# A change to a kernel

A Trainium2 kernel in Tile. Each change is traced through the code before it is run; then its result is given, and at the end why.

## The inputs

From the reference program:

~~~python
D_MODEL = 1024
BATCH = 1
SEQ = 256
DEPTH = 2
GDN_HEADS = 4
GDN_DK = 128
GDN_DV = 128
CONV_WIDTH = 4
GDN_CHUNK = 64
ATT_HEADS = 4
ATT_DH = 128
IDX_HEADS = 4
IDX_DH = 64
TOPK_MAX = 256
Q_BLOCK = 128
GLA_HEADS = 4
GLA_DK = D_MODEL // 2 // GLA_HEADS
GLA_DV = D_MODEL // GLA_HEADS
GLA_RANK = 16
GLA_TAU = 16.0
GLA_CHUNK = 64
N_GROUPS = 4
EXPERTS_PER_GROUP = 8
N_EXPERTS = N_GROUPS * EXPERTS_PER_GROUP
TOP_K_EXPERTS = 2
D_EXPERT = 512
MOE_BLOCK = 128
ROPE_THETA = 10000.0
EPS = 1e-6
GDN_QK = GDN_HEADS * GDN_DK
GDN_V = GDN_HEADS * GDN_DV
ATT_W = ATT_HEADS * ATT_DH
EVEN_SPLITS = [GDN_QK, GDN_QK, GDN_V, GDN_V, GDN_HEADS, GDN_HEADS,
               ATT_W, ATT_W, ATT_W, IDX_HEADS * IDX_DH, IDX_DH, IDX_HEADS]
EVEN_IN = int(sum(EVEN_SPLITS))
EVEN_MIX = GDN_V + ATT_W
ODD_SPLITS = [GLA_HEADS * GLA_DK, GLA_HEADS * GLA_DK, GLA_HEADS * GLA_DV,
              GLA_HEADS * GLA_DV, GLA_RANK]
ODD_IN = int(sum(ODD_SPLITS))
ODD_MIX = GLA_HEADS * GLA_DV
def setup_inputs(seed=0):
    out = dict(first_inputs(seed))
    for name, value in second_inputs(seed + 1).items():
        if name != "x":
            out[name + "_2"] = value
    return out
def setup_inputs(seed=0):
    import zlib
    import numpy as np
    out = dict(_drawn_inputs(seed))
    spreads = {}
    factors = {'norm_mix': 2.814,
     'gdn_dt_bias': 8.0,
     'gdn_out_norm': 6.363,
     'gla_b_gate2': 3.718,
     'gla_out_norm': 8.0,
     'router_group_b': 8.0,
     'router_exp_b': 5.638,
     'b_gate_2': 8.0,
     'b_forget_2': 64.0,
     'mla_q_norm_2': 8.0,
     'mla_kv_norm_2': 8.0,
     'conv_b_2': 5.904,
     'conv_ln_g_2': 7.117,
     'conv_ln_b_2': 8.0,
     'b_router_group_2': 8.0,
     'b_router_expert_2': 7.271}
    for name, (base, spread) in spreads.items():
        noise = np.random.default_rng([zlib.crc32(name.encode()), seed]).standard_normal(out[name].shape)
        drawn = base * np.exp(spread * noise) if base else spread * noise
        out[name] = jnp.asarray(drawn.astype(out[name].dtype))
    for name, factor in factors.items():
        out[name] = (out[name] * factor).astype(out[name].dtype)
    return out
~~~

## The kernel

This version passes the check below. Parts that the changes do not touch are left out, as marked.

~~~python
import math
from contextlib import ExitStack, nullcontext
import numpy as np
import concourse.bass as bass
import concourse.tile as tile
from concourse import mybir
import concourse._compat as _compat
def _quiet(msg, *args, **kwargs):
    pass
_compat.warn_once_per_call_stack = _quiet
_compat.log.warn_once_per_call_stack = _quiet
F32 = mybir.dt.float32
F32R = mybir.dt.float32r
I32 = mybir.dt.int32
# ... lines 15 to 22 left out
BIG = 1.0e30
ORDER = (0, 3, 1, 2)
def _offsets(sizes):
    o, r = 0, {}
    for name, n in sizes:
# ... lines 28 to 37 stand in the diff
        self.cp = ctx.enter_context(tc.tile_pool(name="const", bufs=1))
        self.ring = ctx.enter_context(tc.tile_pool(name="ring", bufs=slots))
        self.rings = [self.ring] * slots
        self.loaded, self.ordered = None, False
    def pool(self, ctx, name, bufs=1, space=None):
        kw = {"space": space} if space is not None else {}
        return ctx.enter_context(self.tc.tile_pool(name=name, bufs=bufs, reuse_waits="tile", **kw))
    def more(self, ctx, slots, name):
        pool = self.pool(ctx, name, bufs=slots) if slots else None
        self.rings = self.rings + [pool] * slots
        return pool
    def less(self, pool):
        self.rings = [r for r in self.rings if r is not pool]
    def constants(self, ctx):
        nc, cp = self.nc, self.cp
        tp = self.pool(ctx, "scratch")
        it = tp.tile([128, 128], I32, name="it")
# ... lines 55 to 57 left out
        self.id = cp.tile([128, 128], F32, name="ident")
        nc.vector.tensor_scalar(self.id, d, 0.0, None, op0=ALU.is_equal)
        self.le = cp.tile([128, 128], F32, name="le")
        nc.vector.tensor_scalar(self.le, d, 0.0, None, op0=ALU.is_ge)
        self.lt = cp.tile([128, 128], F32, name="lt")
# ... lines 63 to 112 stand in the diff
            self.nc.vector.memset(t, value)
            self.made[value] = t
        return self.made[value]
    def table(self, after, name="natural_log_exp_and_others"):
# ... lines 117 to 121 left out
    def slot(self, src, shape):
        n = int(np.prod(shape[1:]))
# ... lines 124 to 126 left out
        for i in range(parts):
            v = self.scratch()[:, :m]
            with self.tc.issue_after(self.loaded) if self.loaded is not None else nullcontext():
# ... lines 130 to 134 left out
class Blocks:
    def __init__(self, views, shape):
        self.views, self.shape, self.per = views, shape, shape[1] // len(views)
# ... lines 138 to 142 left out
    c.nc.scalar.activation(l, x, AF.Ln, bias=c.col(eps), scale=scale)
    return c.nc.scalar.activation(out, l, AF.Exp, scale=-0.5)
def rms(c, p, x, xn, eps, name, table=False):
# ... lines 146 to 156 left out
def layernorm(c, p, x, eps, name, g=None, b=None):
# ... lines 158 to 176 left out
def turn(c, p, ps, src, n, out, scale=None, shift=None, hi=None, lo=None, tag=None, dg=None):
# ... lines 178 to 182 left out
        q3 = q.rearrange("p (a b) -> p a b", b=256)
# ... lines 184 to 211 left out
def operands(c, p, ps, src, scale=None, shift=None, dg=None):
# ... lines 213 to 220 left out
def mm3(c, wp, qs, x, w, apart=False):
# ... lines 222 to 231 left out
    late = []
# ... lines 233 to 244 left out
def project(c, wp, ps, x, src, n, evac, nk=8, apart=False):
    w = c.slot(src, [128, nk, n])
    qs = [ps.tile([128, 512], F32, name="pj", tag="pj", bufs=c.npj) for t in range(2)]
# ... lines 248 to 267 left out
    qs = [ps.tile([128, 512], F32, name="pj", tag="pj", bufs=c.npj) for i in range(2)]
# ... lines 269 to 273 left out
def rows(c, dg, ps, col, out, tag=None):
# ... lines 275 to 277 left out
    tag = tag or ("mm", c.nmm)
# ... lines 279 to 285 stand in the diff
    nc.sync.dma_start(pi, c.a[pos_name])
    room = p.tile([128, 512], F32, name="rope", tag="h")
    pf, fr = room[:, 0:2], room[:, 2:2 + n]
    nc.vector.tensor_copy(pf, pi)
    nc.sync.dma_start(fr, c.a["freq_" + pos_name][0:1, :].to_broadcast([128, n]))
    an = room[:, 100:100 + 2 * n].rearrange("p (a b) -> p a b", b=n)
    for t in range(2):
        nc.vector.tensor_scalar(an[:, t], fr, pf[:, t:t + 1], None, op0=ALU.mult)
    k = room[:, 300:300 + 2 * n].rearrange("p (a b) -> p a b", b=n)
    magic = 1.5 * 2.0 ** 23
    nc.vector.tensor_scalar(k, an, 1.0 / (2.0 * math.pi), magic, op0=ALU.mult, op1=ALU.add)
    nc.vector.tensor_scalar(k, k, -magic, None, op0=ALU.add)
    c1 = 6.28125
    c2 = math.floor((2.0 * math.pi - c1) * 2.0 ** 21) / 2.0 ** 21
    c3 = 2.0 * math.pi - c1 - c2
# ... lines 301 to 308 stand in the diff
    nc.vector.tensor_scalar(cs, cs, -2.0, 1.0, op0=ALU.mult, op1=ALU.add)
    o = 0
    for d in dims:
        out.append((cs[:, :, o:o + d], sn[:, :, o:o + d]))
        o += d
def rope(c, p, x, out, cs, tag="h"):
    nc = c.nc
    h, f = x.shape[2], x.shape[3] // 2
    co = cs[0][:, :, None, :].to_broadcast([128, 2, h, f])
    si = cs[1][:, :, None, :].to_broadcast([128, 2, h, f])
# ... lines 319 to 323 left out
    t = p.tile([128, 2, h, f], F32, name="rot", tag=tag)
# ... lines 325 to 337 stand in the diff
def ada(c, p, ps, l, j0, n):
    nc = c.nc
    bank = []
    def step(j):
        def f():
# ... lines 343 to 346 left out
            for k in range(8):
                g = k % 4
                nc.tensor.matmul(q[32 * g:32 * g + 32, :], c.cond[:, k, 31 - j:63 - j], w[:, k, :],
                                 start=j == 0 and k < 4, stop=j == n - 1 and k >= 4, skip_group_check=True)
            if j == n - 1:
                ev = p.tile([128, 512], F32, name="adev", tag="h")
                nc.scalar.activation(ev, q, AF.Copy)
                q = ps.tile([128, 512], F32, name="mm", tag="mm", bufs=c.nmm)
                for i in range(4):
                    nc.tensor.matmul(q[:, i * n:(i + 1) * n], ev[:, i * 128:(i + 1) * 128], c.sel[:, :n],
                                     start=True, stop=True)
                o = 4 * j0
                b = c.vec("ada_b")[:, l * 48 + o:l * 48 + o + 4 * n]
                nc.vector.tensor_add(c.mod[:, l, o:o + 4 * n].rearrange("p (j i) -> p i j", i=4),
# ... lines 361 to 364 left out
def gain_of(c, p, l, which, norm, name):
    g = p.tile([128, 8], F32, name=name)
# ... lines 367 to 377 stand in the diff
        q = ps.tile([128, 512], F32, name="mm", tag="mm", bufs=c.nmm)
        for k in range(8):
            nc.tensor.matmul(q[0:1, 0:36], shift[:, k:k + 1], wr[:, k], start=k == 0, stop=k == 7)
        if centred:
            for k in range(8):
# ... lines 383 to 389 stand in the diff
        nc.vector.tensor_copy(self.base[:, :n], q[:, :n])
        self.q = None
        if centred:
            self.st = p.tile([128, 2, 2, 6], F32, name="hst")
        else:
            self.st = p.tile([128, 2, 2], F32, name="hss")
    def half(self, t, hf):
        c, nc, p, ps = self.c, self.c.nc, self.p, self.ps
        x = c.x[:, t, hf * 512:hf * 512 + 512]
        if self.q is None:
            self.q = ps.tile([128, 512], F32, name="mm", tag="mm", bufs=c.nmm)
            self.first = True
# ... lines 402 to 404 left out
        if self.centred:
# ... lines 406 to 439 left out
def router(c, p, ps, L):
# ... lines 441 to 446 left out
    key = p.tile([128, 2, 1], F32, name="rkey")
# ... lines 448 to 472 left out
    def rest():
        ge = p.tile([128, 2, 4], F32, name="rge")
# ... lines 475 to 498 left out
def overfull(c, sp, tok, scale, shift, out, w, pos, n, nf, w1_of, w2_of, gate, room, hT):
    nc, tc = c.nc, c.tc
    o1, o2 = room[0][:, 0:1024].rearrange("p (a b) -> p a b", b=128), room[0][:, 1024:2048]
    hd, tm = room[1][:, 0:256], room[1][:, 256:768]
# ... lines 503 to 544 left out
def moe(c, ctx, scale, shift, w13, w2, nf, spare, centred, residual, end):
# ... lines 546 to 654 left out
        pr["ws"] = p.tile([128, 1], F32, name="ws", bufs=2)
        for i in range(2):
            nc.vector.tensor_copy(pr["ws"][64 * i:64 * i + 64], q[64 * i:64 * i + 64, 256 + i:257 + i])
    for pair in range(E // 2):
# ... lines 659 to 670 left out
        if last:
            room, hT, keep = [c.scratch(), c.scratch()], c.scratch(), c.scratch()
# ... lines 673 to 720 left out
def even_mixer(c, xo, p, ps, between):
    nc = c.nc
    H = 4
# ... lines 724 to 726 left out
        return ps.tile([128, 512], F32, name="mm", tag="mm", bufs=c.nmm)
    def trq():
        return ps.tile([128, 512], F32, name="tr", tag="tr", bufs=c.ntr)
# ... lines 730 to 741 left out
    def conv(name, i, xc):
        a = u([128, H, S], "a" + name)
        cw = c.vec("conv_w")
        for h in range(H):
            ch = 4 * i + h
            nc.scalar.activation(a[:, h], xc[:, h], AF.Copy, scale=cw[:, 4 * ch + 3:4 * ch + 4])
            for j in range(3):
                d = 3 - j
                nc.vector.scalar_tensor_tensor(a[:, h, d:], xc[:, h, :S - d], cw[:, 4 * ch + j:4 * ch + j + 1],
                                               a[:, h, d:], op0=ALU.mult, op1=ALU.add)
        act[name] = a
        return nc.scalar.activation(a, a, AF.Silu)
    def l2(name, scale):
# ... lines 755 to 758 left out
        for h in range(0, H, 2):
            q = mmq()
            nc.tensor.matmul(q, c.ones, sq[:, h:h + 2, :].rearrange("p a b -> p (a b)"), start=True, stop=True)
            nc.scalar.activation(r[:, h:h + 2, :].rearrange("p a b -> p (a b)"), q, AF.Ln, bias=c.col(1e-6))
        exp = nc.scalar.activation(r, r, AF.Exp, scale=-0.5, bias=c.col(math.log(scale)))
# ... lines 764 to 784 stand in the diff
    gf = g.rearrange("p a b -> p (a b)")
    nc.tensor.matmul(q[:, 0:8], c.le, gf, start=True, stop=True)
# ... lines 787 to 790 left out
    nc.scalar.activation(egc, gc[:, 1], AF.Exp)
    ekd = p.tile([128, H], F32, name="ekd")
    nc.vector.tensor_sub(ekd, q[:, 8:12], gc[:, 0])
    nc.scalar.activation(ekd, ekd, AF.Exp)
    dns, dts = u([128, 2, H, 128], "dn"), u([128, 2, H, 128], "dt")
    for t in range(2):
        q = mmq()
        for h in range(H):
            nc.tensor.matmul(q[:, h * 128:(h + 1) * 128], g[:, t, h:h + 1].to_broadcast([128, 128]), c.le,
                             start=True, stop=True)
        dn, dt = dns[:, t], dts[:, t]
        for h in range(H):
            x = q[:, h * 128:(h + 1) * 128]
            nc.vector.tensor_scalar(dn[:, h], x, gc[:, t, h:h + 1], 0.0, op0=ALU.subtract, op1=ALU.max)
# ... lines 805 to 811 stand in the diff
    bias = [p.tile([128, 256], F32, name=f"sc{t}") for t in range(2)]
    def scores():
        wi = p.tile([128, 2, 4], F32, name="wi")
        iT, it = u([128, 3, 256], "iT"), u([128, 2, 6, 64], "it")
        rope(c, p, ix[:, :, 0:320].rearrange("p t (h f) -> p t h f", f=64), it[:, :, 0:5], c.rope_i)
        nc.vector.tensor_copy(it[:, :, 5], it[:, :, 4])
        nc.vector.tensor_scalar(wi, ix[:, :, 320:324], 1.0 / 16.0, None, op0=ALU.mult)
# ... lines 819 to 823 left out
        for t in range(2):
            n, sc = 128 * (t + 1), bias[t]
            for h in range(4):
# ... lines 827 to 831 left out
                if h == 0:
                    nc.vector.tensor_scalar(sc[:, :n], re[:, :n], wi[:, t, 0:1], None, op0=ALU.mult)
# ... lines 834 to 840 stand in the diff
            m8 = p.tile([128, 8], F32, name="m8", bufs=2)
            nc.vector.max(m8, sc[:, :n])
# ... lines 843 to 849 stand in the diff
        rope(c, p, r4(src), r4(r), c.rope_a)
# ... lines 851 to 882 left out
    for t in range(2):
        at = attention(t)
# ... lines 885 to 890 left out
    Ls, Us, Ts, AT = [u([128, 2, H, 128], n) for n in ("lt", "U", "T", "at")]
    for t in range(2):
        cols = slice(t * 128, (t + 1) * 128)
        dn, dt = dns[:, t], dts[:, t]
        q = mmq()
        for h in range(H):
            nc.tensor.matmul(q[:, h * 128:(h + 1) * 128], kT[:, h, cols], kT[:, h, cols], start=True, stop=True)
        l = u([128, H, 128], "l", tag="h")
        for h in range(H):
            nc.vector.scalar_tensor_tensor(l[:, h], q[:, h * 128:(h + 1) * 128], beta[:, t, h:h + 1], dn[:, h],
                                           op0=ALU.mult, op1=ALU.mult)
        q = mmq()
        for h in range(H):
            nc.tensor.matmul(q[:, h * 128:(h + 1) * 128], kT[:, h, cols], qT[:, h, cols], start=True, stop=True)
# ... lines 905 to 908 left out
        lt = Ls[:, t]
# ... lines 910 to 925 stand in the diff
            p1 = u([128, H, 128], "p1", tag="h")
# ... lines 927 to 951 left out
    def four(lhs, rhs, first=True, last=True, q=None):
# ... lines 953 to 956 left out
    def v4(q):
# ... lines 958 to 970 left out
    be = p.tile([128, H], F32, name="be")
    nc.vector.tensor_mul(be, beta[:, 1], egc)
    nc.vector.tensor_tensor(r1, v4(q), be[:, :, None].to_broadcast([128, H, 128]), ALU.mult)
# ... lines 974 to 976 left out
    nc.vector.tensor_copy(u1, v4(q))
    step()
    q = four(lambda h: qT[:, h, 128:256], lambda h: s1[:, h])
    nc.vector.tensor_tensor(o[:, 1], v4(q), egc[:, :, None].to_broadcast([128, H, 128]), ALU.mult)
    q = four(lambda h: AT[:, 1, h], lambda h: u1[:, h])
    nc.vector.tensor_add(o[:, 1], o[:, 1], v4(q))
# ... lines 983 to 985 left out
    nc.vector.tensor_reduce(ss, sq, AX.X, ALU.add)
    rs = p.tile([128, 2, H], F32, name="ors")
# ... lines 988 to 994 stand in the diff
def softmax_attention(c, p, ps, out, n, heads, scale, qk, bias, v, dv):
    nc = c.nc
    e = p.tile([128, heads, 256], F32, name="att", tag="u")
    for h in range(0, heads, 2):
        q = ps.tile([128, 512], F32, name="mm", tag="mm", bufs=c.nmm)
        for j in range(2):
            a, b = qk(h + j)
            nc.tensor.matmul(q[:, j * 256:j * 256 + n], a, b, start=True, stop=True)
        for j in range(2):
            x = q[:, j * 256:j * 256 + n]
            nc.vector.scalar_tensor_tensor(e[:, h + j, :n], x, scale, bias[:, :n], op0=ALU.mult, op1=ALU.add)
# ... lines 1006 to 1009 left out
    for h in range(heads):
        nc.scalar.activation(e[:, h, :n], e[:, h, :n], AF.Exp, bias=mx[:, h:h + 1], accum_out=sm[:, h:h + 1])
# ... lines 1012 to 1022 left out
    q = ps.tile([128, 512], F32, name="mm", tag="mm", bufs=c.nmm)
# ... lines 1024 to 1028 left out
def gla_mixer(c, xo, p, ps):
    nc = c.nc
    H = 4
    def u(shape, name, dt=F32, tag="u"):
        return p.tile(shape, dt, name=name, tag=tag)
    def mmq():
# ... lines 1035 to 1040 stand in the diff
    wh, wl = [p.tile([128, 512], F32R, name=n, tag="ws")[:, :128] for n in ("wh", "wl")]
    nc.scalar.activation(wh, w, AF.Copy)
# ... lines 1043 to 1064 left out
        q3 = q.rearrange("p (a b) -> p a b", b=256)
# ... lines 1066 to 1070 left out
    qk = []
# ... lines 1072 to 1077 left out
    at = [u([128, H, 128], "att", tag="h") for t in range(2)]
# ... lines 1079 to 1084 left out
    for t in range(2):
        v = pairs(kT, qT, t)
        nc.vector.tensor_mul(at[t], v, c.id[:, None, :].to_broadcast([128, H, 128]))
# ... lines 1088 to 1090 left out
    for lv in range(7):
        m = 1 << lv
# ... lines 1093 to 1099 left out
        nc.scalar.activation(e, e, AF.Exp)
        v4 = lambda x: x.rearrange("p h (b s m) -> p (h b) s m", s=2, m=m)
        ke, qe = sides[lv % 2]
        nc.vector.tensor_mul(v4(ke)[:, :, 0], v4(kT)[:, :, 0], e4[:, :, 0])
# ... lines 1104 to 1110 stand in the diff
    for h in range(H):
        nc.vector.tensor_scalar(kd[:, h], b[:, h, 0:128], bl[:, h:h + 1], None, op0=ALU.subtract)
    nc.scalar.activation(kd, kd, AF.Exp, scale=-1.0)
# ... lines 1114 to 1120 left out
    nc.scalar.activation(qg, b[:, :, 128:256], AF.Exp)
# ... lines 1122 to 1125 left out
    rt, silus = [u([128, 2, 512], f"rt{i}") for i in range(2)], []
    for i in range(2):
# ... lines 1128 to 1134 stand in the diff
        q = mmq()
        for j in range(2):
# ... lines 1137 to 1141 left out
    for i in range(2):
        o = os_[i]
        for t in range(2):
            q = mmq()
            for j in range(2):
                h = 2 * i + j
                d = q[:, j * 256:(j + 1) * 256]
                nc.tensor.matmul(d, at[t][:, h], v[i][:, t, j * 256:(j + 1) * 256], start=True, stop=t == 0)
# ... lines 1150 to 1156 left out
        nc.vector.tensor_reduce(ss, sq, AX.X, ALU.add)
        rs = p.tile([128, 4], F32, name="ors", bufs=2)
        rsqrt(c, p, rs, ss, 1.0 / 256, 1e-6, "or")
        nc.vector.tensor_tensor(o4, o4, rs[:, :, None].to_broadcast([128, 4, 256]), ALU.mult)
# ... lines 1161 to 1167 stand in the diff
    if e is None:
        e = p.tile([128, H, n], F32, name="att", tag="u" if t else "h")
    for i in range(0, H, 2):
        q = ps.tile([128, 512], F32, name="mm", tag="mm", bufs=c.nmm)
        q3 = q.rearrange("p (a b) -> p a b", b=256)[:, :, :n]
        for j in range(2):
            qk(PAIRED[i + j], q3[:, j])
        d = e[:, i:i + 2]
        if masked:
            nc.vector.scalar_tensor_tensor(d, q3, scale, d, op0=ALU.mult, op1=ALU.subtract)
        else:
# ... lines 1179 to 1185 stand in the diff
    for i in range(H):
        nc.scalar.activation(e[:, i], e[:, i], AF.Exp, bias=mx[:, i:i + 1], accum_out=sm[:, i:i + 1])
    rc = p.tile([128, H], F32, name="arc", bufs=2)
    nc.vector.reciprocal(rc, sm)
    eT = p.tile([128, t + 1, H, 128], F32, name="attT", tag="u" if t else "h")
    for s in range(t + 1):
        q = ps.tile([128, 512], F32, name="tr", tag="tr", bufs=c.ntr)
        for i in range(H):
            nc.tensor.transpose(q[:, i * 128:(i + 1) * 128], e[:, i, s * 128:(s + 1) * 128], c.id)
        nc.scalar.activation(eT[:, s].rearrange("p a b -> p (a b)"), q, AF.Copy)
    q = ps.tile([128, 512], F32, name="mm", tag="mm", bufs=c.nmm)
    for i in range(H):
        for s in range(t + 1):
            nc.tensor.matmul(q[:, i * 64:(i + 1) * 64], eT[:, s, i], v(s, PAIRED[i]), start=s == 0, stop=s == t)
    o4 = out.rearrange("p (b a) f -> p a b f", b=2)
    nc.vector.tensor_tensor(o4, q[:, :256].rearrange("p (a b f) -> p a b f", a=2, b=2),
                            rc.rearrange("p (a b) -> p a b", b=2)[:, :, :, None].to_broadcast([128, 2, 2, 64]), ALU.mult)
def branch_mixer(c, l, xo, p, ps, evac_out):
    nc = c.nc
    H = 4
# ... lines 1206 to 1209 left out
        return ps.tile([128, 512], F32, name="mm", tag="mm", bufs=c.nmm)
    def trq():
        return ps.tile([128, 512], F32, name="tr", tag="tr", bufs=c.ntr)
    def half(h):
        return slice(64 * (h % 2), 64 * (h % 2) + 64)
# ... lines 1215 to 1225 stand in the diff
    rms(c, p, m0[:, :, 0:256], [cq[:, t, 0:256] for t in range(2)], 1e-5, "mq")
    rms(c, p, m0[:, :, 256:384], [cq[:, t, 256:384] for t in range(2)], 1e-5, "mk")
    cT = u([128, 3, 256], "cT")
    turn(c, p, ps, lambda t, k: cq[:, t, k * 128:(k + 1) * 128], 3, cT, c.vec("mla_norm")[:, 3 * l:3 * l + 3])
# ... lines 1230 to 1234 left out
    q3 = q.rearrange("p (a b) -> p a b", b=256)
# ... lines 1236 to 1240 left out
    q3 = q.rearrange("p (a b) -> p a b", b=256)
# ... lines 1242 to 1246 left out
    vm = p.tile([128, 2, H, 64], F32, name="vm", tag="s2")
    q = mmq()
    q3 = q.rearrange("p (t h f) -> p t h f", t=4, f=32)
# ... lines 1250 to 1259 left out
    nc.scalar.activation(vm.rearrange("p t h f -> p (t h f)"), q, AF.Copy)
# ... lines 1261 to 1263 left out
        q3 = q.rearrange("p (a b) -> p a b", b=256)
# ... lines 1265 to 1269 left out
    for t in range(2):
        def mla(h, d, t=t):
            n, r = 128 * (t + 1), slice(64 * (h % 2), 64 * (h % 2) + 32)
# ... lines 1273 to 1279 stand in the diff
    project(c, p, ps, xo, a["wi"][l, 2], 512, to(c, vv))
    v4 = vv.rearrange("p t (i h f) -> p t i h f", i=2, f=64)
    lf = p.tile([128, 2, H], F32, name="lf")
    nc.scalar.activation(lf, lg, AF.Abs)
    nc.scalar.activation(lf, lf, AF.Exp, scale=-1.0)
    nc.scalar.activation(lf, lf, AF.Ln, bias=c.col(1.0))
    nc.vector.scalar_tensor_tensor(f2(lf), f2(lg), 0.0, f2(lf), op0=ALU.min, op1=ALU.subtract)
    q = mmq()
    nc.tensor.matmul(q[:, 0:4], c.le, lf[:, 0], start=True, stop=True)
    nc.tensor.matmul(q[:, 4:8], c.le, lf[:, 1], start=True, stop=False)
# ... lines 1290 to 1292 left out
    ef = [u([128, H, 128], "att", tag="h"), u([128, H, 256], "att")]
    for i in range(0, H, 2):
        q = mmq()
        q3 = q.rearrange("p (a b) -> p a b", b=256)
        for j in range(2):
            x = [lf[:, t, PAIRED[i + j]:PAIRED[i + j] + 1].to_broadcast([128, 128]) for t in range(2)]
            nc.tensor.matmul(q3[:, j, 0:128], x[0], c.le, start=True, stop=True)
            nc.tensor.matmul(q3[:, j, 128:256], x[0], c.ones, start=True, stop=False)
            nc.tensor.matmul(q3[:, j, 128:256], x[1], c.le, start=False, stop=True)
# ... lines 1302 to 1315 stand in the diff
    sqT, skT = [[x[half(h), h // 2] for h in PAIRED] for x in st]
    ls = [u([128, H, 256], "ls0"), u([128, H, 128], "ls1", tag="h")]
    at = [u([128, H, 256], "at0"), u([128, H, 128], "at1", tag="h")]
    for s in range(2):
        n = 256 - 128 * s
        tmp = u([128, H, n], "lst", tag="u" if s == 0 else "h")
        for h in range(0, H, 2):
# ... lines 1323 to 1329 left out
            nc.vector.tensor_scalar(ls[s][:, h:h + 2], x, -1.0, 0.0, op0=ALU.mult, op1=ALU.min)
        nc.scalar.activation(tmp, tmp, AF.Exp, scale=-1.0)
        nc.scalar.activation(tmp, tmp, AF.Ln, bias=c.col(1.0))
        nc.vector.tensor_sub(ls[s], ls[s], tmp)
        nc.vector.tensor_mul(ls[s][:, :, 0:128], ls[s][:, :, 0:128], c.lt[:, None, :].to_broadcast([128, H, 128]))
    for s in range(2):
        n = 256 - 128 * s
        for h in range(0, H, 2):
            q = mmq()
            q3 = q.rearrange("p (a b) -> p a b", b=256)
# ... lines 1340 to 1350 stand in the diff
    c.table(exp, "silu_and_others")
    sb = mmq()
    for h in range(H):
        d = sb[half(h), (h // 2) * 256:(h // 2) * 256 + 256]
        i = PAIRED.index(h)
        nc.tensor.matmul(d, v4[:, 0, 0, h], at[0][:, i], start=True, stop=False)
        nc.tensor.matmul(d[:, 128:256], v4[:, 1, 0, h], at[1][:, i], start=False, stop=True)
# ... lines 1358 to 1360 left out
    q3 = sb.rearrange("p (a b) -> p a b", b=256)
# ... lines 1362 to 1382 left out
                nc.vector.tensor_scalar(ya[:, j], xc[:, j, 0:S], w, c.vec("conv_b2")[:, 2 * l + j:2 * l + j + 1],
                                        op0=ALU.mult, op1=ALU.add)
# ... lines 1385 to 1388 left out
        q3 = q.rearrange("p (a b) -> p a b", b=256)
# ... lines 1390 to 1399 left out
    nc.vector.tensor_scalar(hb, c.vec("b_gate")[:, 32 * l:32 * l + 32], 0.5, None, op0=ALU.mult)
    gt, mg, mo = {}, [u([128, 4, 256], f"mg{i}") for i in range(2)], []
# ... lines 1402 to 1410 left out
        gt[hf, n] = x
# ... lines 1412 to 1423 left out
            qs = [ps.tile([128, 512], F32, name="pj", tag="pj", bufs=c.npj) for t in range(2)]
# ... lines 1425 to 1544 left out
def mixers_1(c, l):
    nc, x = c.nc, c.x
    with ExitStack() as ctx:
        p = Units(c, ctx, MIXU[l])
        c.npj, c.nmm, c.ntr = 2, 3 if l == 0 else 4, 2
        ps = c.pool(ctx, "mixp", space=PSUM)
# ... lines 1551 to 1558 stand in the diff
            hd = head()
# ... lines 1560 to 1567 left out
        for t in range(2):
            nc.vector.tensor_scalar(ss[:, t, 0:1], ss[:, t, 0:1], 1.0 / D, 1e-6, op0=ALU.mult, op1=ALU.add)
            nc.scalar.activation(ss[:, t, 1:2], ss[:, t, 1:2], AF.Ln, scale=1.0 / D, bias=ss[:, t, 0:1])
            nc.scalar.activation(r[:, t:t + 1], ss[:, t, 1:2], AF.Exp, scale=-0.5)
            dg.append(p.tile([128, 128], F32, name="nd", tag="h"))
            nc.scalar.activation(dg[t], c.id, AF.Copy, scale=r[:, t:t + 1])
        g = gain_of(c, p, l, 1, c.vec("norm_mix")[:, 8 * l:8 * l + 8], "gm")
        xo = operands(c, p, ps, lambda t, k: x[:, t, k * 128:(k + 1) * 128], g, c.mod[:, l, 0:8], dg)
        if l == 0:
# ... lines 1577 to 1583 left out
            hd = head()
# ... lines 1585 to 1588 left out
        for hf in range(2):
            gr = p.tile([128, 512], F32, name="gr", tag="h")
            rows(c, p.tile([128, 4, 128], F32, name="dg", tag="h"), ps, c.mod[:, l, 16 + 4 * hf:20 + 4 * hf], gr)
            def ev(t, q, hf=hf, gr=gr):
# ... lines 1593 to 1595 left out
                hd.half(t, hf)
            project(c, p, ps, oo, c.a["wo1"][l, hf], 512, ev, apart=hf == 1)
def mixers_2(c, l):
    nc, x = c.nc, c.x
    with ExitStack() as ctx:
        p = Units(c, ctx, MIXU[2])
        c.npj, c.nmm, c.ntr = PS2
# ... lines 1603 to 1610 stand in the diff
            nc.scalar.dma_start(fn, c.a["final_norm"][0:1, :].to_broadcast([128, 1024]))
            for t in range(2):
                nc.vector.scalar_tensor_tensor(x[:, t], x[:, t], ALPHA, fn, op0=ALU.mult, op1=ALU.mult)
        else:
            o = (l - 1) * 32 + 16
            xo = operands(c, p, ps, src, c.vec("lnc")[:, o:o + 8], c.vec("lnc")[:, o + 8:o + 16])
            residual_2(c, [p.tile([128, 1024], F32, name="lnr", tag="u") for i in range(2)], l - 1, 2, x)
        def out(t, hf, q):
            d = x[:, t, hf * 512:hf * 512 + 512]
            nc.vector.tensor_add(d, d, q)
            hd.half(t, hf)
# ... lines 1622 to 1632 left out
class Units:
    def __init__(self, c, ctx, bufs):
        self.p, self.bufs = c.pool(ctx, "units"), bufs
    def tile(self, shape, dt, name, tag=None, bufs=None):
        kw = {}
        if tag is not None:
            kw["tag"] = tag
            bufs = self.bufs.get(tag, bufs)
        if bufs is not None:
            kw["bufs"] = bufs
        return self.p.tile(shape, dt, name=name, **kw)
def body(tc, a, upto=99):
    nc = tc.nc
    with ExitStack() as ctx:
# ... lines 1647 to 1653 stand in the diff
                if n < upto:
# ... lines 1655 to 1664 left out
def blocks(w, cols, pad=None):
    w = np.asarray(w)[:, cols]
    k = w.shape[0] // 128
    return w.reshape(k, 128, w.shape[1]).transpose(1, 0, 2).reshape(128, -1)
def layout(v):
# ... lines 1670 to 1679 left out
    i, j = np.meshgrid(r(128), r(128))
    for lv in range(7):
        h = 1 << lv
        m.append((i // (2 * h) == j // (2 * h)) & (i % (2 * h) >= h) & (j % (2 * h) < h))
    m.append(m[0].T)
    o["masks"] = np.stack(m, 1).astype(np.float32)
    col = lambda w: w.reshape(-1, 128).T
    parts_ = {"c": col(g("c")), "ada_b": col(g("ada_b")), "norm_mix": col(g("norm_mix")),
              "norm_ffn": col(g("norm_ffn")),
              "conv_w": g("gdn_conv_w")[0].reshape(4, 12, 128).transpose(2, 1, 0).reshape(128, 48),
              "mla_norm": np.concatenate([np.concatenate([col(g("mla_q_norm_2")[l]), col(g("mla_kv_norm_2")[l])], 1)
                                          for l in range(2)], 1),
              "conv_w2": g("conv_w_2").reshape(2, 31, 2, 128).transpose(3, 0, 2, 1).reshape(128, 124),
              "conv_b2": col(g("conv_b_2")),
              "lnc": np.concatenate([col(g(n)[l]) for l in range(2)
# ... lines 1695 to 1706 stand in the diff
    cut = lambda w, n=512: w.reshape(w.shape[0] // 128, 128, w.shape[1] // n, n).transpose(2, 1, 0, 3) \
        .reshape(w.shape[1] // n, 128, -1)
    o["ada"] = np.stack([cut(g("ada_w")[l]) for l in range(2)])
    w0 = g("even_w_in")[0]
    o["w0"] = cut(np.concatenate([w0[:, 0:2048], w0[:, 2056:3592]], 1))
    o["w0b"] = blocks(w0, np.r_[3592:3916, 2048:2056])
    w1 = g("gla_w_in")[0]
    o["w1"] = cut(w1[:, :3072])
    o["w1b"] = blocks(w1, np.r_[3072:3088])
    o["gate2"] = np.concatenate([g("gla_w_gate2")[0], g("gla_b_gate2")], 0)
    o["wo1"] = np.stack([cut(g("even_w_out")[0]), cut(g("gla_w_out")[0])])
    wr = [np.concatenate([g("router_group_w")[l], g("router_exp_w")[l].transpose(1, 0, 2).reshape(1024, 32)], 1)
          for l in range(2)]
    wr += [np.concatenate([g("w_router_group_2")[l], g("w_router_expert_2")[l]], 1) for l in range(2)]
    o["wr"] = np.stack([blocks(w, r(36)) for w in wr])
# ... lines 1722 to 1760 left out
~~~

## The check

Each version is built for the chip and then run in the instruction-level simulator with its race detector on. The run must end, and the outputs must be finite and agree with the reference within bounds. A version can fail by a data race, a semaphore race, a deadlock, NaN or inf, wrong values, a read of memory that it has not written, or a refusal by the build. The simulator fills memory that was never written with NaN and refuses most reads of bytes that still belong to an earlier tile. Tile gives a tile its slot at its first write; tiles of one tag take their slots in the order in which the code first writes them, while other ready work may be reordered; a deadlock over slots is found when the kernel is built. The race detector takes semaphore waits and drains, with what follows from them, as order. Queue order serves between TensorE's matmuls and transposes, except in the row-tile case below; on another engine it does not order a compute instruction's write after an earlier compute instruction's read, whatever the distance. It also counts as data races, when nothing orders them, two engines on one PSUM bank and 32-partition quadrant, reads included; two matmuls from different row tiles of one tiling mode into one bank and quadrant; and two Pool instructions in which different Q7 cores both read or both write the same 16 partitions, the cores being counted from each operand's start partition. A wait on an engine's compute instruction covers its earlier compute instructions. Most reads of SBUF or PSUM bytes last written under another tensor's name are refused, padding included.

## Change 1, to the kernel above

~~~diff
--- before.py
+++ after.py
@@ -28,10 +28,12 @@
         r[name] = (o, n)
         o += n
     return r, o
-COLS, NCOL = _offsets([("c", 8), ("ada_b", 96), ("norm_mix", 16), ("norm_ffn", 16), ("conv_w", 48),
-                       ("mla_norm", 6), ("conv_w2", 124), ("conv_b2", 4), ("lnc", 64), ("final", 8), ("b_gate", 64)])
-ROWS, NROW = _offsets([("dt_bias", 4), ("a_log", 4), ("gdn_norm", 128), ("gla_norm", 256), ("b_forget", 8),
-                       ("rb", 144)])
+COLS = {"cols": _offsets([("norm_mix", 16), ("norm_ffn", 16), ("lnc", 64), ("final", 8)]),
+        "cols_0": _offsets([("c", 8), ("ada_b", 96), ("conv_w", 48)]),
+        "cols_2": _offsets([("mla_norm", 6), ("conv_w2", 124), ("conv_b2", 4), ("b_gate", 64)])}
+ROWS = {"rows_0": _offsets([("dt_bias", 4), ("a_log", 4), ("gdn_norm", 128)]),
+        "rows_1": _offsets([("gla_norm", 256)]),
+        "rows_2": _offsets([("b_forget", 8)])}
 class Core:
     def __init__(self, tc, a, ctx, slots):
         self.tc, self.nc, self.a = tc, tc.nc, a
@@ -63,50 +65,48 @@
         nc.vector.tensor_scalar(self.lt, d, 0.0, None, op0=ALU.is_gt)
         self.ones = cp.tile([128, 128], F32, name="ones")
         nc.vector.memset(self.ones, 1.0)
-        self.ge = cp.tile([128, 128], F32, name="ge")
-        nc.vector.tensor_scalar(self.ge, d, 0.0, None, op0=ALU.is_le)
-        self.gt = cp.tile([128, 128], F32, name="gt")
-        nc.vector.tensor_scalar(self.gt, d, 0.0, None, op0=ALU.is_lt)
-        self.neg = cp.tile([128, 128], F32, name="neg")
-        nc.vector.tensor_scalar(self.neg, d, 0.0, -BIG, op0=ALU.is_gt, op1=ALU.mult)
-        self.negs = cp.tile([128, 128], F32, name="negs")
-        nc.vector.tensor_scalar(self.negs, d, 0.0, -BIG, op0=ALU.is_le, op1=ALU.mult)
         dn = tp.tile([128, 4], I32, name="it3")
         nc.gpsimd.iota(dn, pattern=[[-1, 4]], base=4, channel_multiplier=0)
         self.down = cp.tile([128, 4], F32, name="down")
         nc.vector.tensor_copy(self.down, dn)
-        self.cols = cp.tile([128, NCOL], F32, name="cols")
-        nc.sync.dma_start(self.cols, self.a["cols"])
-        self.x = cp.tile([128, 2, 1024], F32, name="x")
-        nc.sync.dma_start(self.x, self.a["x"].rearrange("(t p) d -> p t d", p=128))
-        self.made = {}
         it2 = tp.tile([128, CAP], I32, name="it2")
         nc.gpsimd.iota(it2, pattern=[[1, CAP]], base=1, channel_multiplier=0)
         self.iota = cp.tile([128, CAP], F32, name="iota")
         nc.vector.tensor_copy(self.iota, it2)
+        self.made, self.vecs = {}, {}
+        self.x = cp.tile([128, 2, 1024], F32, name="x")
+        self.mod = cp.tile([128, 2, 48], F32, name="mod")
         self.L = cp.tile([128, 2, 36], F32, name="logits")
         self.tok = cp.tile([128, 2, 3], F32, name="tok")
         self.gain = cp.tile([128, 8], F32, name="gain")
-    def late(self, p):
-        nc, cp = self.nc, self.cp
-        self.rowt = cp.tile([128, NROW], F32, name="rowt")
-        nc.sync.dma_start(self.rowt, self.a["rows"][0:1, :].to_broadcast([128, NROW]))
-        self.mt = cp.tile([128, 7, 128], F32, name="mt")
-        nc.sync.dma_start(self.mt, self.a["masks"][:, 0:7])
-        self.ml1 = cp.tile([128, 128], F32, name="ml1")
-        nc.sync.dma_start(self.ml1, self.a["masks"][:, 7])
-        self.mti = self.mt.bitcast(I32)
+    def first(self, p):
+        self.vectors(p, "cols_0")
+        self.nc.sync.dma_start(self.x, self.a["x"].rearrange("(t p) d -> p t d", p=128))
+        self.vectors(self.cp, "cols")
+    def vectors(self, p, key):
+        of, n = (COLS if key in COLS else ROWS)[key]
+        t = p.tile([128, n], F32, name=key)
+        self.nc.sync.dma_start(t, self.a[key] if key in COLS else self.a[key][0:1, :].to_broadcast([128, n]))
+        for name, (o, m) in of.items():
+            self.vecs[name] = t[:, o:o + m]
+    def levels(self, p):
+        t = p.tile([128, 7, 128], F32, name="mt")
+        self.nc.sync.dma_start(t, self.a["masks"][:, 0:7])
+        return t
+    def mask(self, p, name, of, invert, scale=None):
+        t = p.tile([128, 128], F32, name=name)
+        a, b = (-1.0, 1.0) if invert else (1.0, 0.0)
+        if scale is not None:
+            a, b = a * scale, b * scale
+        self.nc.vector.tensor_scalar(t, of, a, b, op0=ALU.mult, op1=ALU.add)
+        return t
     def ropes(self, p):
         r = []
-        tables(self, p, "pos_1", (64, 32), r)
-        tables(self, p, "pos_2", (16,), r)
+        tables(self, p, p, "pos_1", (64, 32), r)
+        tables(self, p, self.cp, "pos_2", (16,), r)
         self.rope_a, self.rope_i, self.rope_2 = r
     def vec(self, name):
-        o, n = COLS[name]
-        return self.cols[:, o:o + n]
-    def row(self, name):
-        o, n = ROWS[name]
-        return self.rowt[:, o:o + n]
+        return self.vecs[name]
     def col(self, value):
         if value not in self.made:
             t = self.cp.tile([128, 1], F32, name=f"c{len(self.made)}")
@@ -279,7 +279,7 @@
     q = ps.tile([128, 512], F32, name=tag[0], tag=tag[0], bufs=tag[1])
     nc.tensor.matmul(q, c.ones, dg.rearrange("p a b -> p (a b)"), start=True, stop=True)
     nc.scalar.activation(out, q, AF.Copy)
-def tables(c, p, pos_name, dims, out):
+def tables(c, p, keep, pos_name, dims, out):
     nc = c.nc
     n = sum(dims)
     pi = p.tile([128, 2], I32, name="pi" + pos_name)
@@ -301,8 +301,8 @@
     for cc in (c1, c2, c3):
         nc.vector.scalar_tensor_tensor(an, k, -cc, an, op0=ALU.mult, op1=ALU.add)
     nc.vector.tensor_scalar(an, an, 3.1415925, -3.1415925, op0=ALU.min, op1=ALU.max)
-    sn = c.cp.tile([128, 2, n], F32, name="sn" + pos_name)
-    cs = c.cp.tile([128, 2, n], F32, name="cs" + pos_name)
+    sn = keep.tile([128, 2, n], F32, name="sn" + pos_name)
+    cs = keep.tile([128, 2, n], F32, name="cs" + pos_name)
     nc.scalar.activation(sn, an, AF.Sin)
     nc.scalar.activation(cs, an, AF.Sin, scale=0.5)
     nc.vector.tensor_mul(cs, cs, cs)
@@ -325,13 +325,12 @@
     nc.vector.tensor_mul(out[:, :, :, f:], b, co)
     nc.vector.tensor_mul(t, a, si)
     nc.vector.tensor_add(out[:, :, :, f:], out[:, :, :, f:], t)
-def ada_start(c, ctx):
+def ada_start(c, p):
     nc = c.nc
-    c.cond = c.cp.tile([128, 8, 63], F32, name="cond")
+    c.cond = p.tile([128, 8, 63], F32, name="cond")
     nc.vector.memset(c.cond, 0.0)
     nc.scalar.activation(c.cond[:, :, 31], c.vec("c"), AF.Silu)
-    c.mod = c.cp.tile([128, 2, 48], F32, name="mod")
-    c.sel = c.cp.tile([128, 12], F32, name="sel")
+    c.sel = p.tile([128, 12], F32, name="sel")
     nc.vector.tensor_add(c.sel, c.id[:, 0:12], c.id[:, 32:44])
     nc.vector.tensor_add(c.sel, c.sel, c.id[:, 64:76])
     nc.vector.tensor_add(c.sel, c.sel, c.id[:, 96:108])
@@ -367,11 +366,13 @@
     c.nc.vector.scalar_tensor_tensor(g, c.mod[:, l, 8 * which:8 * which + 8], 1.0, norm, op0=ALU.add, op1=ALU.mult)
     return g
 class Head:
-    def __init__(self, c, p, ps, wr_src, scale, shift, bias, eps, centred):
+    def __init__(self, c, p, ps, i, scale, shift, eps, centred):
         nc = c.nc
         self.c, self.p, self.ps, self.eps, self.centred = c, p, ps, eps, centred
         wr = p.tile([128, 8, 36], F32, name="wr")
-        nc.scalar.dma_start(wr, wr_src.rearrange("p (a b) -> p a b", b=36))
+        nc.scalar.dma_start(wr, c.a["wr"][i].rearrange("p (a b) -> p a b", b=36))
+        bias = p.tile([1, 36], F32, name="wrb")
+        nc.sync.dma_start(bias, c.a["rb"][i:i + 1, :])
         self.wg = p.tile([128, 8, 36], F32, name="wg")
         nc.vector.tensor_tensor(self.wg, wr, scale[:, :, None].to_broadcast([128, 8, 36]), ALU.mult)
         n = 72 if centred else 36
@@ -383,7 +384,7 @@
                 nc.tensor.matmul(q[0:1, 36:72], c.ones[:, 0:1], self.wg[:, k], start=k == 0, stop=k == 7)
         one = p.tile([1, 72], F32, name="hone")
         nc.vector.tensor_copy(one[:, :n], q[0:1, :n])
-        nc.vector.tensor_add(one[:, 0:36], one[:, 0:36], bias[0:1])
+        nc.vector.tensor_add(one[:, 0:36], one[:, 0:36], bias)
         q = ps.tile([128, 512], F32, name="mm", tag="mm", bufs=c.nmm)
         nc.tensor.matmul(q[:, :n], c.ones[0:1, :], one[:, :n], start=True, stop=True)
         self.base = p.tile([128, 72], F32, name="hbase")
@@ -764,21 +765,24 @@
         nc.vector.tensor_mul(s, s, r)
         return exp
     ix = block(7, "ix", 332)
-    c.late(p)
+    c.vectors(p, "rows_0")
+    mt, ml1 = c.levels(p), p.tile([128, 128], F32, name="ml1")
+    nc.sync.dma_start(ml1, c.a["masks"][:, 7])
+    gt, neg = c.mask(p, "gt", c.le, True), c.mask(p, "neg", c.lt, False, -BIG)
     beta = p.tile([128, 2, H], F32, name="beta")
     nc.scalar.activation(beta, ix[:, :, 324:328], AF.Exp, scale=-1.0)
     nc.vector.tensor_scalar(beta, beta, 1.0, None, op0=ALU.add)
     nc.vector.reciprocal(beta, beta)
     g = p.tile([128, 2, H], F32, name="g")
     ga = p.tile([128, 2, H], F32, name="ga")
-    nc.vector.tensor_add(g, ix[:, :, 328:332], c.row("dt_bias")[:, None, :].to_broadcast([128, 2, H]))
+    nc.vector.tensor_add(g, ix[:, :, 328:332], c.vec("dt_bias")[:, None, :].to_broadcast([128, 2, H]))
     nc.scalar.activation(ga, g, AF.Abs)
     nc.scalar.activation(ga, ga, AF.Exp, scale=-1.0)
     nc.scalar.activation(ga, ga, AF.Ln, bias=c.col(1.0))
     nc.vector.scalar_tensor_tensor(g.rearrange("p a b -> p (a b)"), g.rearrange("p a b -> p (a b)"), 0.0,
                                    ga.rearrange("p a b -> p (a b)"), op0=ALU.max, op1=ALU.add)
     al = p.tile([128, H], F32, name="al")
-    nc.scalar.activation(al, c.row("a_log"), AF.Exp)
+    nc.scalar.activation(al, c.vec("a_log"), AF.Exp)
     nc.vector.tensor_mul(g, g, al[:, None, :].to_broadcast([128, 2, H]))
     nc.vector.tensor_scalar(g, g, -1.0, None, op0=ALU.mult)
     q = mmq()
@@ -805,7 +809,7 @@
             nc.vector.tensor_scalar(dt[:, h], x, gc[:, t, h:h + 1], 0.0, op0=ALU.subtract, op1=ALU.min)
         nc.scalar.activation(dn, dn, AF.Exp, scale=-1.0)
         last = nc.scalar.activation(dt, dt, AF.Exp)
-        nc.vector.tensor_mul(dn, dn, c.gt[:, None, :].to_broadcast([128, H, 128]))
+        nc.vector.tensor_mul(dn, dn, gt[:, None, :].to_broadcast([128, H, 128]))
         nc.vector.tensor_mul(dt, dt, c.le[:, None, :].to_broadcast([128, H, 128]))
     c.table(last, "silu_and_others")
     c.ropes(p)
@@ -834,7 +838,7 @@
                 else:
                     nc.vector.scalar_tensor_tensor(sc[:, :n], re[:, :n], wi[:, t, h:h + 1], sc[:, :n],
                                                    op0=ALU.mult, op1=ALU.add)
-            nc.vector.tensor_add(sc[:, n - 128:n], sc[:, n - 128:n], c.neg)
+            nc.vector.tensor_add(sc[:, n - 128:n], sc[:, n - 128:n], neg)
     def best(t, last):
         n, sc = 128 * (t + 1), bias[t]
         for i in range(2):
@@ -843,7 +847,7 @@
             nc.vector.match_replace(sc[:, :n], m8, sc[:, :n], -3.0e38)
         if last:
             nc.vector.tensor_scalar(sc[:, :n], sc[:, :n], -2.0e38, -BIG, op0=ALU.is_gt, op1=ALU.mult)
-            nc.vector.tensor_add(sc[:, n - 128:n], sc[:, n - 128:n], c.neg)
+            nc.vector.tensor_add(sc[:, n - 128:n], sc[:, n - 128:n], neg)
     def heads(i, name):
         src, r = block(i, name), u([128, 2, 512], name + "r")
         r4 = lambda x: x.rearrange("p t (h f) -> p t h f", f=128)
@@ -910,16 +914,16 @@
         nc.scalar.activation(lt, q.rearrange("p (a b) -> p a b", b=128), AF.Copy)
         Ti, Ui = Ts[:, t], Us[:, t]
         idb = c.id[:, None, :].to_broadcast([128, H, 128])
-        nc.vector.tensor_mul(Ti, l, c.ml1[:, None, :].to_broadcast([128, H, 128]))
+        nc.vector.tensor_mul(Ti, l, ml1[:, None, :].to_broadcast([128, H, 128]))
         nc.vector.tensor_sub(Ti, idb, Ti)
-        nc.vector.tensor_mul(Ui, lt, c.mt[:, 0:1, :].to_broadcast([128, H, 128]))
+        nc.vector.tensor_mul(Ui, lt, mt[:, 0:1, :].to_broadcast([128, H, 128]))
         nc.vector.tensor_sub(Ui, idb, Ui)
     for m in range(1, 7):
         for t in range(2):
             between()
             step()
             lm = u([128, H, 128], "lm", tag="h")
-            nc.gpsimd.tensor_tensor(lm, Ls[:, t], c.mt[:, m:m + 1, :].to_broadcast([128, H, 128]), ALU.mult)
+            nc.gpsimd.tensor_tensor(lm, Ls[:, t], mt[:, m:m + 1, :].to_broadcast([128, H, 128]), ALU.mult)
             q = mmq()
             for h in range(H):
                 nc.tensor.matmul(q[:, h * 128:(h + 1) * 128], lm[:, h], Ts[:, t, h], start=True, stop=True)
@@ -988,7 +992,7 @@
     rsqrt(c, p, rs, ss, 1.0 / 128, 1e-6, "or")
     for t in range(2):
         z4 = zt[:, t].rearrange("p (a b) -> p a b", b=128)
-        nc.vector.tensor_mul(z4, z4, c.row("gdn_norm")[:, None, :].to_broadcast([128, H, 128]))
+        nc.vector.tensor_mul(z4, z4, c.vec("gdn_norm")[:, None, :].to_broadcast([128, H, 128]))
         nc.vector.tensor_tensor(o[:, t], o[:, t], rs[:, t, :, None].to_broadcast([128, H, 128]), ALU.mult)
         nc.vector.tensor_mul(o[:, t], o[:, t], z4)
     return o, ob
@@ -1035,6 +1039,8 @@
         return ps.tile([128, 512], F32, name="mm", tag="mm", bufs=c.nmm)
     def trq():
         return ps.tile([128, 512], F32, name="tr", tag="tr", bufs=c.ntr)
+    c.vectors(p, "rows_1")
+    mti = c.levels(p).bitcast(I32)
     gT = p.tile([17, 256], F32, name="gT")
     nc.gpsimd.memset(gT, 1.0)
     w = c.slot(c.a["w1b"], [128, 128])
@@ -1104,7 +1110,7 @@
         nc.vector.tensor_mul(v4(qe)[:, :, 1], v4(qT)[:, :, 1], e4[:, :, 1])
         for t in range(2):
             v = pairs(ke, qe, t)
-            nc.vector.copy_predicated(at[t], c.mti[:, lv:lv + 1, :].to_broadcast([128, H, 128]), v)
+            nc.vector.copy_predicated(at[t], mti[:, lv:lv + 1, :].to_broadcast([128, H, 128]), v)
     bl = p.tile([128, H], F32, name="bl")
     nc.vector.tensor_copy(bl, b[:, :, 127])
     kd = u([128, H, 128], "kd", tag="h")
@@ -1128,7 +1134,7 @@
         project(c, p, ps, xo, c.a["w1"][4 + i], 512, lambda t, q, i=i: silus.append(to(c, rt[i], AF.Silu)(t, q)))
         for t in range(2):
             r4 = rt[i][:, t].rearrange("p (a b) -> p a b", b=256)
-            nc.vector.tensor_mul(r4, r4, c.row("gla_norm")[:, None, :].to_broadcast([128, 2, 256]))
+            nc.vector.tensor_mul(r4, r4, c.vec("gla_norm")[:, None, :].to_broadcast([128, 2, 256]))
     c.table(silus[-1])
     s1 = u([128, H, 256], "s1")
     for i in range(2):
@@ -1161,7 +1167,7 @@
         nc.vector.tensor_mul(o, o, rt[i])
     return os_
 PAIRED = (0, 2, 1, 3)
-def attend(c, p, ps, out, t, scale, qk, v, e=None):
+def attend(c, p, ps, out, t, scale, qk, v, neg, e=None):
     nc = c.nc
     H, n = 4, 128 * (t + 1)
     masked = e is not None
@@ -1179,7 +1185,7 @@
             if t:
                 nc.scalar.activation(d[:, :, :128], q3[:, :, :128], AF.Copy, scale=scale)
             nc.vector.scalar_tensor_tensor(d[:, :, n - 128:], q3[:, :, n - 128:], scale,
-                                           c.neg[:, None, :].to_broadcast([128, 2, 128]), op0=ALU.mult, op1=ALU.add)
+                                           neg[:, None, :].to_broadcast([128, 2, 128]), op0=ALU.mult, op1=ALU.add)
     mx = p.tile([128, H], F32, name="amx", bufs=2)
     nc.vector.tensor_reduce(mx, e, AX.X, ALU.max, negate=True)
     sm = p.tile([128, H], F32, name="asm", bufs=2)
@@ -1215,11 +1221,14 @@
     def two(name, tag="s2"):
         return p.tile([128, 2, 256], F32, name=name, tag=tag)
     f2 = lambda x: x.rearrange("p a b -> p (a b)")
+    c.vectors(p, "cols_2")
+    c.vectors(p, "rows_2")
+    neg, ge, negs = [c.mask(p, n, c.lt, i, f) for n, i, f in (("neg", False, -BIG), ("ge", True, None), ("negs", True, -BIG))]
     ys = {n: p.tile([128, 2, H, 64], F32, name=f"y{n}", tag="s2") for n in (0, 2, 3)}
     m0 = u([128, 2, 420], "m0")
     project(c, p, ps, xo, a["wi0"][l], 420, to(c, m0))
     lg = p.tile([128, 2, H], F32, name="lg")
-    nc.vector.tensor_add(lg, m0[:, :, 416:420], c.row("b_forget")[:, None, l * 4:l * 4 + 4].to_broadcast([128, 2, H]))
+    nc.vector.tensor_add(lg, m0[:, :, 416:420], c.vec("b_forget")[:, None, l * 4:l * 4 + 4].to_broadcast([128, 2, H]))
     kr = p.tile([128, 2, 1, 32], F32, name="kr")
     rope(c, p, m0[:, :, None, 384:416], kr, c.rope_2, tag="rt")
     cq = u([128, 2, 384], "cq")
@@ -1273,7 +1282,7 @@
             nc.tensor.matmul(d, qn[half(h), h // 2, t * 128:(t + 1) * 128], kn[half(h), h // 2, :n],
                              start=True, stop=False)
             nc.tensor.matmul(d, rT[r, h // 2, t * 128:(t + 1) * 128], rT[r, 2, :n], start=False, stop=True)
-        attend(c, p, ps, ys[0][:, t], t, 96 ** -0.5, mla, lambda s, h: vm[:, s, h])
+        attend(c, p, ps, ys[0][:, t], t, 96 ** -0.5, mla, lambda s, h: vm[:, s, h], neg)
     fx = [two(f"fx{i}") for i in range(2)]
     project_T(c, p, ps, xo, a["wi"][l, 1], lambda i, q: nc.scalar.activation(fx[i], q, AF.Copy))
     vv = u([128, 2, 512], "vv")
@@ -1302,14 +1311,14 @@
         for j in range(2):
             for t in range(2):
                 x = cc[:, t, PAIRED[i + j]:PAIRED[i + j] + 1]
-                nc.vector.scalar_tensor_tensor(ef[t][:, i + j, t * 128:], q3[:, j, t * 128:(t + 1) * 128], x, c.neg,
+                nc.vector.scalar_tensor_tensor(ef[t][:, i + j, t * 128:], q3[:, j, t * 128:(t + 1) * 128], x, neg,
                                                op0=ALU.subtract, op1=ALU.subtract)
             nc.vector.tensor_scalar(ef[1][:, i + j, 0:128], q3[:, j, 0:128], x, None, op0=ALU.subtract)
     for t in range(2):
         def fox(h, d, t=t):
             nc.tensor.matmul(d, fx[0][half(h), h // 2, t * 128:(t + 1) * 128], fx[1][half(h), h // 2, :128 * (t + 1)],
                              start=True, stop=True)
-        attend(c, p, ps, ys[3][:, t], t, 0.125, fox, lambda s, h: v4[:, s, 1, h], ef[t])
+        attend(c, p, ps, ys[3][:, t], t, 0.125, fox, lambda s, h: v4[:, s, 1, h], None, ef[t])
     st = [two(f"st{i}") for i in range(2)]
     project_T(c, p, ps, xo, a["wi"][l, 0],
               lambda i, q: nc.scalar.activation(st[i], q, AF.Copy, scale=0.125 if i == 0 else 1.0))
@@ -1340,11 +1349,11 @@
             for j in range(2):
                 nc.tensor.matmul(q3[:, j, :n], skT[h + j][:, s * 128:(s + 1) * 128], sqT[h + j][:, 128 * s:256],
                                  start=True, stop=False)
-                nc.tensor.matmul(q3[:, j, :n], c.ge, ls[s][:, h + j], start=False, stop=s == 1)
+                nc.tensor.matmul(q3[:, j, :n], ge, ls[s][:, h + j], start=False, stop=s == 1)
                 if s == 0:
                     nc.tensor.matmul(q3[:, j, 128:256], c.ones, ls[1][:, h + j], start=False, stop=True)
             nc.vector.tensor_tensor(at[s][:, h:h + 2, 0:128], q3[:, :, 0:128],
-                                    c.negs[:, None, :].to_broadcast([128, 2, 128]), ALU.add)
+                                    negs[:, None, :].to_broadcast([128, 2, 128]), ALU.add)
             if s == 0:
                 nc.scalar.activation(at[s][:, h:h + 2, 128:256], q3[:, :, 128:256], AF.Copy)
         exp = nc.scalar.activation(at[s], at[s], AF.Exp)
@@ -1551,8 +1560,10 @@
         def head():
             nc.vector.scalar_tensor_tensor(c.gain, c.mod[:, l, 32:40], 1.0, c.vec("norm_ffn")[:, 8 * l:8 * l + 8],
                                            op0=ALU.add, op1=ALU.mult)
-            return Head(c, p, ps, c.a["wr"][l], c.gain, c.mod[:, l, 24:32], c.row("rb")[:, 36 * l:36 * l + 36], 1e-6, False)
+            return Head(c, p, ps, l, c.gain, c.mod[:, l, 24:32], 1e-6, False)
         if l == 0:
+            c.first(p)
+            ada_start(c, p)
             for f in ada(c, p, ps, 0, 0, 4):
                 f()
         else:
@@ -1603,8 +1614,7 @@
         ps = c.pool(ctx, "mixp", space=PSUM)
         src = lambda t, k: x[:, t, k * 128:(k + 1) * 128]
         o = l * 32
-        hd = Head(c, p, ps, c.a["wr"][2 + l], c.vec("lnc")[:, o:o + 8], c.vec("lnc")[:, o + 8:o + 16],
-                  c.row("rb")[:, 36 * (2 + l):36 * (3 + l)], 1e-5, True)
+        hd = Head(c, p, ps, 2 + l, c.vec("lnc")[:, o:o + 8], c.vec("lnc")[:, o + 8:o + 16], 1e-5, True)
         if l == 0:
             xo = operands(c, p, ps, src, c.vec("final"))
             fn = p.tile([128, 1024], F32, name="fn", tag="u")
@@ -1647,7 +1657,6 @@
         c = Core(tc, a, ctx, SLOTS)
         with ExitStack() as c2:
             c.constants(c2)
-        ada_start(c, ctx)
         n = 0
         for l in range(2):
             for f in (mixers_1, experts_1):
@@ -1695,12 +1704,15 @@
                                      for n in ("ln1_g_2", "ln1_b_2", "ln2_g_2", "ln2_b_2")], 1),
               "final": col(g("final_norm")),
               "b_gate": col(g("b_gate_2"))}
-    o["cols"] = np.concatenate([parts_[n] for n in COLS], 1)
+    for k in COLS:
+        o[k] = np.concatenate([parts_[n] for n in COLS[k][0]], 1)
     rb = [np.concatenate([g("router_group_b")[l], g("router_exp_b")[l].ravel()]) for l in range(2)]
     rb += [np.concatenate([g("b_router_group_2")[l], g("b_router_expert_2")[l]]) for l in range(2)]
     rows_ = {"dt_bias": g("gdn_dt_bias")[0], "a_log": g("gdn_a_log")[0], "gdn_norm": g("gdn_out_norm")[0],
-             "gla_norm": g("gla_out_norm")[0], "b_forget": g("b_forget_2").ravel(), "rb": np.concatenate(rb)}
-    o["rows"] = np.concatenate([rows_[n] for n in ROWS])[None]
+             "gla_norm": g("gla_out_norm")[0], "b_forget": g("b_forget_2").ravel()}
+    for k in ROWS:
+        o[k] = np.concatenate([rows_[n] for n in ROWS[k][0]])[None]
+    o["rb"] = np.stack(rb)
     o["final_norm"] = g("final_norm")[None]
     o["lnp"] = np.stack([g(n) for n in ("ln1_g_2", "ln1_b_2", "ln2_g_2", "ln2_b_2")], 1)
     o["conv_ln"] = np.concatenate([g("conv_ln_g_2"), g("conv_ln_b_2")], 1)
~~~

### Trace

1. The hunks in order.
 - COLS and ROWS become dicts of tables: `cols` 104 columns, `cols_0` 152, `cols_2` 198, `rows_0` 136, `rows_1` 256, `rows_2` 8.
 - `constants` drops `ge`, `gt`, `neg`, `negs`, the `cols` load and the `x` load. It allocates `mod` and creates `made` and `vecs`.
 - `late` is replaced by `first`, `vectors`, `levels` and `mask`; `vec` reads a dict and `row` goes.
 - `tables` takes a pool `keep`.
 - `ada_start` puts `cond` and `sel` in `p`.
 - `Head` takes an index and loads a [1,36] tile `wrb`.
 - `even_mixer`, `gla_mixer` and `branch_mixer` load their own vectors and masks into `p`; `attend` takes `neg`.
 - `mixers_1` at l=0 calls `c.first(p)` and `ada_start(c, p)`; `body` loses its `ada_start`.
 - `layout` emits one array per table, plus `rb`.

2. Tables and layout. `_offsets` returns `(r, o)`, and `of, n = (COLS if key in COLS else ROWS)[key]` unpacks it in that order. The host side concatenates over `COLS[k][0]`, whose keys are in insertion order, the same order that gave the offsets. For `cols_0`: c at 0..8, ada_b at 8..104, conv_w at 104..152. For `cols`: norm_mix 0..16, norm_ffn 16..32, lnc 32..96, final 96..104. The widths match the `parts_` entries, for example conv_w with 48. All eleven old column names appear once across the three tables, and all old row names but `rb` appear once. `rb` is stacked as four rows of 4+32 = 36, so `rb[i:i+1, :]` is [1,36], equal to the old slice 36*i to 36*i+36. How the inputs are declared to the build is on omitted lines.

3. Do the derived masks equal the old ones? The kept ones are `le` = (d>=0) and `lt` = (d>0).
 - `gt` was (d<0). Now it is le * -1 + 1, which is 0 at d>=0 and 1 at d<0. Equal.
 - `neg` was (d>0) * -BIG. Now a = -BIG, b = 0.0 * -BIG = -0.0, giving -BIG at d>0 and a zero elsewhere. Equal for an add or a subtract.
 - `ge` was (d<=0). Now it is 1 - lt. Equal.
 - `negs` was (d<=0) * -BIG. Now a = (-1.0) * (-BIG) = BIG and b = 1.0 * -BIG. At d>0 the sum is BIG - BIG; both immediates round to the same fp32 magnitude, so it is exactly 0. At d<=0 it is -BIG. No infinity arises, as 1e30 is within fp32.

4. Who writes each vector before its first read? In `mixers_1` at l=0, `c.first(p)` loads `cols_0`, then `x`, then `cols`. Only then does `ada_start` read `c.vec("c")`, and `ada(c, p, ps, 0, 0, 4)` reads `ada_b`. `head()` is only defined above that point, so its read of `norm_ffn` comes later. `x` is first read by the mixer after the branch. `mod` is a `cp` tile written by `ada`, as before. `made` exists before any `c.col`, since `constants` runs first in `body`. Closed by that program order, from which Tile derives the waits.

5. Do any tables outlive their pool? `cols_0`, `cond` and `sel` live in the unit pool of `mixers_1(0)`. `conv_w` is read only in `conv` of `even_mixer`. `ada` for l=1 needs `cond`, `sel` and `ada_b`; at l=1 `mod` must already be complete when the other branch builds its head. `even_mixer` takes `between`, which it calls once per inner trip of the loop over `m` and `t`, 6*2 = 12 times there, with the pool still open. The lines that build that list are omitted, so whether every step is done inside `mixers_1(0)` is not printed. Nothing printed calls `ada` in the expert phase.

6. The later phases. `mixers_1(1)` reads norm_mix, norm_ffn and gla_norm: the first two are in `cp`, and `c.vectors(p, "rows_1")` loads the third before `c.vec("gla_norm")`. `mixers_2` reads lnc and final from `cp`. `branch_mixer` reloads `cols_2` and `rows_2` for each l, ahead of b_forget, mla_norm, conv_b2 and b_gate. `self.vecs[name]` is overwritten on each call, so l=1 reads the new tile and not the released one. `b_forget` holds 8 columns and the slice `l * 4:l * 4 + 4` ends at 8.

7. Ropes. `tables(self, p, p, "pos_1", ...)` puts sines and cosines for rope_a and rope_i in the even pool, and both are read in `even_mixer`. `pos_2` goes to `self.cp`, and `rope_2` is read two phases later in `branch_mixer`. `c.ropes(p)` is called only in the even mixer, so this lifetime needs `cp`, and it has it.

8. Do new names share a single slot with another tile? Untagged tiles keep separate slots by name, as `sc0` and `sc1` do. New names in the even pool: cols_0, cond, sel, rows_0, mt, ml1, gt, neg, wrb, snpos_1, cspos_1. The tile named "lt" uses tag "u". In the branch pool: cols_2, rows_2, neg, ge, negs, wrb. The dict variable `gt` in `branch_mixer` is not a tile. No printed untagged tile repeats these names, and each is created once per pool, so no slot is waited for twice.

9. Scoping. `neg` is read by the closures `scores` and `best` after its assignment. `mt` is local and the loop variable is `m`. `attend` uses `neg` only in the unmasked branch; the fox call passes None with `ef[t]`, so `masked` is true and None is never indexed. The mla call passes `neg` positionally and leaves `e` at None.

10. Engines and operands. `mask` is a VectorE `tensor_scalar` from SBUF to SBUF. `wrb` is a one-partition load, added to `one[:, 0:36]`, also at partition 0. `mti` is a bitcast view of the tile loaded by DMA, indexed like the old one. The Pool multiply reads `mt` from partition 0, so both inputs and the output use the same core split. PSUM is not touched.

11. Does reusing the scratch bytes race? The unit pool may now place cols_0 or cond over the iota scratch. A VectorE memset of `cond` after a VectorE read needs a real wait, as queue order does not serve. Tile tracks releases over all accessors of the old tile, and the unit pool is opened with the same `reuse_waits="tile"`. The Trainium skill, on two DMAs through one engine, says that only a completion semaphore orders dependent transfers; Tile generates those for every tile dependency here.

12. Space. The old `cp` held 454*4 = 1816 bytes of columns and 544*4 = 2176 of rows in every phase, besides the masks, `cond` and the ropes. Each phase now holds a subset plus at most a 144-byte `wrb`, so every phase shrinks. No sum is needed.

13. Weighing. No printed line gives a fault. The riskiest new access is `ada` for l=1 on `cond`, `sel` and `ada_b` from a phase-local pool. The printed support is `between`, called inside `even_mixer` while that pool is open. The mask algebra is exact and each vector is loaded before its use. The forecast is a pass, with the omitted users of removed attributes as the remaining doubt.

Verdict before the run: it passes the check (chance of passing: 85 in 100).

### Result

The version passed the check.

## Why change 1 passed

A near version deadlocked:

~~~text
DeadlockException: Deadlock detected!
Tile mask_9318 (needed by I-9319, InstTensorScalarPtr from kernel.py::101) is waiting for a slot of tag 'mask' (without tag= or offset=, a tile's tag is its name) of pool 'units' (bufs=1); all of that tag's slots are held by mask_9316.
Tile mm_10117 (needed by I-10118, InstMatmult from kernel.py::1350) is waiting for a slot of tag 'mm' (without tag= or offset=, a tile's tag is its name) of pool 'mixp' (bufs=3); all of that tag's slots are held by mm_10092, mm_10101, mm_10111.
[cut]
~~~

From that version to this one:

~~~diff
--- before.py
+++ after.py
@@ -94,6 +94,6 @@
         self.nc.sync.dma_start(t, self.a["masks"][:, 0:7])
         return t
-    def mask(self, p, of, invert, scale=None):
-        t = p.tile([128, 128], F32, name="mask")
+    def mask(self, p, name, of, invert, scale=None):
+        t = p.tile([128, 128], F32, name=name)
         a, b = (-1.0, 1.0) if invert else (1.0, 0.0)
         if scale is not None:
@@ -769,5 +769,5 @@
     mt, ml1 = c.levels(p), p.tile([128, 128], F32, name="ml1")
     nc.sync.dma_start(ml1, c.a["masks"][:, 7])
-    gt, neg = c.mask(p, c.le, True), c.mask(p, c.lt, False, -BIG)
+    gt, neg = c.mask(p, "gt", c.le, True), c.mask(p, "neg", c.lt, False, -BIG)
     beta = p.tile([128, 2, H], F32, name="beta")
     nc.scalar.activation(beta, ix[:, :, 324:328], AF.Exp, scale=-1.0)
@@ -1224,5 +1224,5 @@
     c.vectors(p, "cols_2")
     c.vectors(p, "rows_2")
-    neg, ge, negs = c.mask(p, c.lt, False, -BIG), c.mask(p, c.lt, True), c.mask(p, c.lt, True, -BIG)
+    neg, ge, negs = [c.mask(p, n, c.lt, i, f) for n, i, f in (("neg", False, -BIG), ("ge", True, None), ("negs", True, -BIG))]
     ys = {n: p.tile([128, 2, H, 64], F32, name=f"y{n}", tag="s2") for n in (0, 2, 3)}
     m0 = u([128, 2, 420], "m0")
~~~

The easiest place to break is `c.mask`, called three times into one Units pool in `branch_mixer`. A tile without a tag takes its name as tag, and the pool gives the tag "mask" one slot, as the message states (bufs=1). `t = p.tile([128, 128], F32, name=name)` with "neg", "ge" and "negs" gives each mask its own slot.

The near version named all three "mask". The instruction ids fit the last score loop. The s=0 trips take 9 ids each, with one more for the Exp, and the first s=1 trip takes 6: mm_10092, mm_10101, mm_10111, mm_10117. So mask_9316 is likely `ge` and mask_9318 `negs`; the message does not name them. `ge` stays held until its last matmul, in the fourth trip. The first trip's bank is freed only after `tensor_tensor` adds `negs`, which has no slot. Three trips hold the three "mm" slots and the fourth waits. That closes the cycle.

`gt` and `neg` in `even_mixer` shared the name too. The printed reads of `gt` do not need `neg`, so no cycle shows there; that mixer alone was not run. The old kernel held these masks as separately named `cp` tiles. The mask algebra is also exact: `negs` gives BIG - BIG = 0 at d>0.

On a chip. No chip run of this version is shown, and a pass in the simulator leaves that open.

The trace in hindsight. The forecast was right. Step 8 decided it: distinct names, each made once per pool, so no slot is shared. It did not work through how `ge` and `negs` overlap in the score loop, and step 13 ranked the `ada` lifetime above this risk.

Step 7 is false in "read two phases later": from the even mixer, experts_1(0), mixers_1(1), experts_1(1), final_norm and mixers_2(0) follow, so `branch_mixer` is five phases later. Its conclusion that `pos_2` needs `cp` stands.

Steps 2 and 5 rested on left-out lines, for the input declarations and for the list behind `between`; the pass settles both for this build and simulator.

To carry over. When constant tiles move into a helper that allocates from a pool with one slot per name, check that tiles live together get different names. Follow the PSUM slots held by readers of the later tile while the earlier one still has reads to come.
